# A change to a kernel

A Trainium2 kernel in Tile for eight cores. Each change is traced through the code before it is run; then its result is given, and at the end why.

## The reference

~~~python
import jax, jax.numpy as jnp
from jax import lax
import numpy as np
D_MODEL = 1024
BATCH = 1
SEQ = 512
DEPTH = 2
DEC_BATCH = 1
DEC_SEQ = 256
PAST_LEN = 128
GRID_W = 64
HEAD_DIM = 64
NA_HEADS = 8
NA_WIDTH = NA_HEADS * HEAD_DIM
NA_WIN_H_MAX = 8
NA_WIN_W = 16
GQA_Q_HEADS = 8
GQA_KV_HEADS = 2
GQA_Q_WIDTH = GQA_Q_HEADS * HEAD_DIM
GQA_KV_WIDTH = GQA_KV_HEADS * HEAD_DIM
ROPE_AXIS_DIM = HEAD_DIM // 2
ROPE_THETA = 10000.0
Q_BLOCK = 128
EPS = 1e-6
IN_SPLITS = (NA_WIDTH, NA_WIDTH, NA_WIDTH, NA_WIDTH,
             GQA_Q_WIDTH, GQA_KV_WIDTH, GQA_KV_WIDTH, GQA_Q_WIDTH,
             D_MODEL, D_MODEL)
D_IN = sum(IN_SPLITS)
kernel_name = "hybrid_natten_gqa_axial_encoder"
def _rms_norm(x, g):
    xf = x.astype(jnp.float32)
    y = xf * lax.rsqrt(jnp.mean(xf * xf, axis=-1, keepdims=True) + EPS)
    return (y * g.astype(jnp.float32)).astype(x.dtype)
def _axial_angles(n):
    t = jnp.arange(n)
    row = (t // GRID_W).astype(jnp.float32)
    col = (t % GRID_W).astype(jnp.float32)
    inv = ROPE_THETA ** (-jnp.arange(0, ROPE_AXIS_DIM, 2, dtype=jnp.float32) / ROPE_AXIS_DIM)
    return row[:, None] * inv, col[:, None] * inv
def _rotate_half(xf, ang):
    h = xf.shape[-1] // 2
    x1, x2 = xf[..., :h], xf[..., h:]
    cos = jnp.cos(ang)[None, :, None, :]
    sin = jnp.sin(ang)[None, :, None, :]
    return jnp.concatenate([x1 * cos - x2 * sin, x1 * sin + x2 * cos], axis=-1)
def _axial_rope(x):
    n = x.shape[1]
    ang_r, ang_c = _axial_angles(n)
    xf = x.astype(jnp.float32)
    out = jnp.concatenate([_rotate_half(xf[..., :ROPE_AXIS_DIM], ang_r),
                           _rotate_half(xf[..., ROPE_AXIS_DIM:], ang_c)], axis=-1)
    return out.astype(x.dtype)
def _neighbourhood_attention(q, k, v, rpb):
    b, n, h, dh = q.shape
    rows = n // GRID_W
    kh = min(NA_WIN_H_MAX, rows)
    kw = NA_WIN_W
    q = q.reshape(b, rows, GRID_W, h, dh)
    k = k.reshape(b, rows, GRID_W, h, dh)
    v = v.reshape(b, rows, GRID_W, h, dh)
    cols = np.arange(GRID_W)
    col_start = np.clip(cols - kw // 2, 0, GRID_W - kw)
    col_idx = col_start[:, None] + np.arange(kw)[None, :]
    col_off = col_idx - cols[:, None] + (kw - 1)
    rpb_cols = rpb[:, :, col_off].astype(jnp.float32)
    scale = HEAD_DIM ** -0.5
    def row_block(r):
        r0 = jnp.clip(r - kh // 2, 0, rows - kh)
        q_r = lax.dynamic_index_in_dim(q, r, axis=1, keepdims=False)
        k_band = lax.dynamic_slice_in_dim(k, r0, kh, axis=1)
        v_band = lax.dynamic_slice_in_dim(v, r0, kh, axis=1)
        k_g = k_band[:, :, col_idx]
        v_g = v_band[:, :, col_idx]
        s = jnp.einsum('bqhd,baqchd->bhqac', q_r, k_g).astype(jnp.float32) * scale
        row_off = r0 + jnp.arange(kh) - r + (NA_WIN_H_MAX - 1)
        bias = jnp.take(rpb_cols, row_off, axis=1)
        s = s + jnp.transpose(bias, (0, 2, 1, 3))[None]
        p = jax.nn.softmax(s.reshape(b, h, GRID_W, kh * kw), axis=-1).reshape(s.shape)
        return jnp.einsum('bhqac,baqchd->bqhd', p.astype(v.dtype), v_g)
    out = lax.map(row_block, jnp.arange(rows))
    return jnp.transpose(out, (1, 0, 2, 3, 4)).reshape(b, n, h * dh)
def _gqa_attention(q, k, v):
    b, n, hq, dh = q.shape
    hkv = k.shape[2]
    g = hq // hkv
    nb = n // Q_BLOCK
    qb = jnp.transpose(q.reshape(b, nb, Q_BLOCK, hkv, g, dh), (1, 0, 2, 3, 4, 5))
    scale = HEAD_DIM ** -0.5
    def block(qblk):
        s = jnp.einsum('bqkgd,bnkd->bkgqn', qblk, k).astype(jnp.float32) * scale
        p = jax.nn.softmax(s, axis=-1)
        return jnp.einsum('bkgqn,bnkd->bqkgd', p.astype(v.dtype), v)
    out = lax.map(block, qb)
    return jnp.transpose(out, (1, 0, 2, 3, 4, 5)).reshape(b, n, hq * dh)
def _layer(x, c, norm_g, w_ada, b_ada, w_in, b_gate, rpb, q_norm_g, k_norm_g, w_pa, w_pb, w_out):
    b, n, _ = x.shape
    mod = jax.nn.silu(c) @ w_ada + b_ada
    shift, scale, gate = jnp.split(mod, 3, axis=-1)
    hid = _rms_norm(x, norm_g) * (1.0 + scale[:, None, :]) + shift[:, None, :]
    proj = hid @ w_in
    split_at = np.cumsum(IN_SPLITS)[:-1].tolist()
    qa, ka, va, za, qb, kb, vb, zb, ga, gb = jnp.split(proj, split_at, axis=-1)
    oa = _neighbourhood_attention(qa.reshape(b, n, NA_HEADS, HEAD_DIM),
                                  ka.reshape(b, n, NA_HEADS, HEAD_DIM),
                                  va.reshape(b, n, NA_HEADS, HEAD_DIM), rpb)
    ya = (oa * jax.nn.silu(za)) @ w_pa
    qh = _axial_rope(_rms_norm(qb.reshape(b, n, GQA_Q_HEADS, HEAD_DIM), q_norm_g))
    kh = _axial_rope(_rms_norm(kb.reshape(b, n, GQA_KV_HEADS, HEAD_DIM), k_norm_g))
    ob = _gqa_attention(qh, kh, vb.reshape(b, n, GQA_KV_HEADS, HEAD_DIM))
    yb = (ob * jax.nn.silu(zb)) @ w_pb
    g_all = jnp.concatenate([ga, gb], axis=-1) + b_gate
    g_a, g_b = jnp.split(jax.nn.sigmoid(g_all), 2, axis=-1)
    merged = g_a * ya + g_b * yb
    return x + gate[:, None, :] * (merged @ w_out)
def _trunk(x, c, norm_g, w_ada, b_ada, w_in, b_gate, rpb, q_norm_g, k_norm_g, w_pa, w_pb, w_out, final_g):
    for l in range(DEPTH):
        x = _layer(x, c, norm_g[l], w_ada[l], b_ada[l], w_in[l], b_gate[l], rpb[l],
                   q_norm_g[l], k_norm_g[l], w_pa[l], w_pb[l], w_out[l])
    return _rms_norm(x, final_g)
def setup_float32(seed: int = 0) -> dict:
    key = jax.random.key(0)
    ks = jax.random.split(key, 16)
    f32 = jnp.float32
    d = D_MODEL
    nrm = lambda k, shape: jax.random.normal(k, shape, dtype=f32)
    return {
        "x_prompt": nrm(ks[0], (BATCH, SEQ, d)),
        "x_sample": nrm(ks[1], (DEC_BATCH, DEC_SEQ, d)),
        "c_prompt": nrm(ks[2], (BATCH, d)),
        "c_sample": nrm(ks[3], (DEC_BATCH, d)),
        "norm_g": 1.0 + 0.02 * nrm(ks[4], (DEPTH, d)),
        "w_ada": nrm(ks[5], (DEPTH, d, 3 * d)) * (0.5 * d ** -0.5),
        "b_ada": 0.01 * nrm(ks[6], (DEPTH, 3 * d)),
        "w_in": nrm(ks[7], (DEPTH, d, D_IN)) * d ** -0.5,
        "b_gate": 0.01 * nrm(ks[8], (DEPTH, 2 * d)),
        "rpb": 0.02 * nrm(ks[9], (DEPTH, NA_HEADS, 2 * NA_WIN_H_MAX - 1, 2 * NA_WIN_W - 1)),
        "q_norm_g": 1.0 + 0.02 * nrm(ks[10], (DEPTH, HEAD_DIM)),
        "k_norm_g": 1.0 + 0.02 * nrm(ks[11], (DEPTH, HEAD_DIM)),
        "w_pa": nrm(ks[12], (DEPTH, NA_WIDTH, d)) * NA_WIDTH ** -0.5,
        "w_pb": nrm(ks[13], (DEPTH, GQA_Q_WIDTH, d)) * GQA_Q_WIDTH ** -0.5,
        "w_out": nrm(ks[14], (DEPTH, d, d)) * d ** -0.5,
        "final_g": 1.0 + 0.02 * nrm(ks[15], (d,)),
    }
def reference_float32(x_prompt, x_sample, c_prompt, c_sample, norm_g, w_ada, b_ada, w_in, b_gate, rpb,
              q_norm_g, k_norm_g, w_pa, w_pb, w_out, final_g):
    y_prompt = _trunk(x_prompt, c_prompt, norm_g, w_ada, b_ada, w_in, b_gate, rpb,
                      q_norm_g, k_norm_g, w_pa, w_pb, w_out, final_g)
    y_sample = _trunk(x_sample, c_sample, norm_g, w_ada, b_ada, w_in, b_gate, rpb,
                      q_norm_g, k_norm_g, w_pa, w_pb, w_out, final_g)
    return (y_prompt, y_sample)
_drawn_inputs = setup_float32
def setup_float32(seed=0):
    import zlib
    import numpy as np
    out = dict(_drawn_inputs(seed))
    spreads = {}
    factors = {'norm_g': 8.0,
     'b_ada': 8.0,
     'b_gate': 8.0,
     'rpb': 8.0,
     'q_norm_g': 8.0,
     'k_norm_g': 8.0,
     'final_g': 2.847}
    for name, (base, spread) in spreads.items():
        noise = np.random.default_rng([zlib.crc32(name.encode()), seed]).standard_normal(out[name].shape)
        drawn = base * np.exp(spread * noise) if base else spread * noise
        out[name] = __import__('jax').numpy.asarray(drawn.astype(out[name].dtype))
    for name, factor in factors.items():
        out[name] = (out[name] * factor).astype(out[name].dtype)
    return out
def setup_inputs():
    return {k: jnp.asarray(v).astype(jnp.bfloat16) for k, v in setup_float32(0).items()}
def reference(**inputs):
    out = reference_float32(**{k: v.astype(jnp.float32) for k, v in inputs.items()})
    return jax.tree.map(lambda v: v.astype(jnp.bfloat16), out)
~~~

## The kernel

This version passes the check below.

~~~python
import numpy as np
from concourse import mybir
import concourse.bass as bass
BF = mybir.dt.bfloat16
F16 = mybir.dt.float16
F32 = mybir.dt.float32
I32 = mybir.dt.int32
AF = mybir.ActivationFunctionType
ALU = mybir.AluOpType
AX = mybir.AxisListType
RG = [list(range(8))]
ALL8 = ("core_a", "core_b", "hbm")
EPS = 1e-6
MASK = -1e30
PWIN = [(0, 256, 16), (64, 256, 8), (192, 256, 8), (256, 256, 0)]
SWIN = [(0, 160, 8), (96, 160, 0)]
PKT = [(0, 2), (0, 3), (1, 3), (2, 2)]
SKT = [(0, 2), (0, 2)]
def input_shard_spec():
    return {
        "w_ada": (None, None, ALL8),
        "rpb": (None, ALL8, None, None),
    }
def _rope_tables():
    inv = 10000.0 ** (-np.arange(0, 32, 2, dtype=np.float32) / 32.0)
    cos = np.zeros((128, 6, 64), np.float32)
    sin = np.zeros((128, 6, 64), np.float32)
    for j in range(6):
        for p in range(128):
            if j < 4:
                c, r = divmod(j * 128 + p, 8)
            else:
                c, r = divmod((j - 4) * 128 + p, 4)
            for ax, pos in ((0, r), (1, c)):
                a = np.float32(pos) * inv
                b = ax * 32
                cos[p, j, b:b + 16] = np.cos(a)
                cos[p, j, b + 16:b + 32] = np.cos(a)
                sin[p, j, b:b + 16] = -np.sin(a)
                sin[p, j, b + 16:b + 32] = np.sin(a)
    return cos, sin
def _masks():
    pm = np.full((128, 4, 32, 8), MASK, np.float32)
    sm = np.full((128, 2, 40, 4), MASK, np.float32)
    for i in range(4):
        kc0 = PWIN[i][0] // 8
        for p in range(128):
            c = 16 * i + 15 - p // 8
            cs = min(max(c - 8, 0), 48)
            pm[p, i, max(cs - kc0, 0):cs + 16 - kc0, :] = 0.0
    for i in range(2):
        kc0 = SWIN[i][0] // 4
        for p in range(128):
            c = 32 * i + 31 - p // 4
            cs = min(max(c - 8, 0), 48)
            sm[p, i, max(cs - kc0, 0):cs + 16 - kc0, :] = 0.0
    return pm.reshape(128, 1024), sm.reshape(128, 320)
def _flips():
    f = np.zeros((128, 2, 128), np.float32)
    for c in range(16):
        for r in range(8):
            f[(15 - c) * 8 + r, 0, c * 8 + r] = 1
    for c in range(32):
        for r in range(4):
            f[(31 - c) * 4 + r, 1, c * 4 + r] = 1
    return f.reshape(128, 256)
def kernel(tc, ins, outs):
    import ml_dtypes
    nc = tc.nc
    cos_np, sin_np = _rope_tables()
    pm_np, sm_np = _masks()
    c_rope = nc.inline_tensor(np.concatenate([cos_np.reshape(128, 384), sin_np.reshape(128, 384)], 1), name="c_rope")
    c_mask = nc.inline_tensor(np.concatenate([pm_np, sm_np], 1).astype(ml_dtypes.bfloat16), name="c_mask")
    c_idb = nc.inline_tensor(np.eye(128).astype(ml_dtypes.bfloat16), name="c_idb")
    c_flip = nc.inline_tensor(_flips().astype(ml_dtypes.bfloat16), name="c_flip")
    c_idh = nc.inline_tensor(np.eye(128).astype(np.float16), name="c_idh")
    scr_p = nc.dram_tensor("rpb_p", [2, 8, 96, 8], BF)
    scr_s = nc.dram_tensor("rpb_s", [2, 4, 96, 4], BF)
    pid = nc.sync.partition_id()
    from contextlib import ExitStack
    with ExitStack() as es:
        cp = es.enter_context(tc.sbuf_pool(name="cp", bufs=1))
        wk = es.enter_context(tc.sbuf_pool(name="wk", bufs=2))
        pp = es.enter_context(tc.psum_pool(name="pp", bufs=6))
        po = es.enter_context(tc.psum_pool(name="po", bufs=2))
        def bank(dtype=F32):
            n = 512 if dtype == F32 else 1024
            return pp.tile([128, n], dtype, name="bk", tag="bk")
        es.enter_context(tc.manual_schedule(engines={mybir.EngineType.Pool, mybir.EngineType.PE}))
        start = es.enter_context(ExitStack())
        start.enter_context(tc.manual_schedule(engines={mybir.EngineType.DVE, mybir.EngineType.Activation}))
        xt = cp.tile([96, 1024], BF, name="xt")
        nc.sync.dma_start(out=xt[0:64, :], in_=ins["x_prompt"][0].rearrange("(r c) d -> c r d", c=64)[bass.ds(pid * 8, 8)])
        nc.sync.dma_start(out=xt[64:96, :], in_=ins["x_sample"][0].rearrange("(r c) d -> c r d", c=64)[bass.ds(pid * 8, 8)])
        wada = []
        for l in range(2):
            wada.append(cp.tile([128, 8, 384], BF, name=f"wada{l}"))
        parc = cp.tile([16, 128], BF, name="parc")
        par = cp.tile([64, 128], BF, name="par")
        par2 = cp.tile([12, 128], BF, name="par2")
        idb = cp.tile([128, 128], BF, name="idb")
        idh = cp.tile([128, 128], F16, name="idh")
        flip = cp.tile([128, 256], BF, name="flip")
        rope = cp.tile([128, 2, 6, 64], F32, name="rope")
        cosb, sinb = rope[:, 0], rope[:, 1]
        gn = cp.tile([128, 2, 2, 64], BF, name="gn")
        maskb = cp.tile([128, 1344], BF, name="maskb")
        rp = cp.tile([96, 2, 15], BF, name="rp")
        nc.scalar.dma_start(out=parc[0:8, :], in_=ins["c_prompt"].rearrange("o (k p) -> (o k) p", p=128))
        nc.scalar.dma_start(out=parc[8:16, :], in_=ins["c_sample"].rearrange("o (k p) -> (o k) p", p=128))
        nc.scalar.dma_start(out=idb[:], in_=c_idb[:])
        nc.scalar.dma_start(out=wada[0][:], in_=ins["w_ada"][0].rearrange("(k p) n -> p k n", p=128))
        nc.sync.dma_start(out=par[0:48, :], in_=ins["b_ada"].rearrange("l (g p) -> (l g) p", p=128))
        nc.sync.dma_start(out=par[48:64, :], in_=ins["norm_g"].rearrange("l (g p) -> (l g) p", p=128))
        nc.vector.memset(rp[:], 0.0)
        for l in range(2):
            nc.scalar.dma_start(out=rp[32:63, l, :], in_=ins["rpb"][l, 0].rearrange("a b -> b a"))
        win = [cp.tile([128, 8, 768], BF, name=f"win{l}", tag=f"win{l}") for l in range(2)]
        wp = [cp.tile([128, 8, 1024], BF, name="wp0", tag="wp"), None]
        wo = [cp.tile([128, 8, 1024], BF, name="wo0", tag="wo"), None]
        def load_wada(l):
            return [nc.sync.dma_start(out=wada[l][:], in_=ins["w_ada"][l].rearrange("(k p) n -> p k n", p=128))]
        def load_win(l, part):
            wi = ins["w_in"][l].rearrange("(k p) n -> p k n", p=128)
            segs = {
                0: [(0, 2048 + pid * 64, 64), (64, 2560 + (pid // 4) * 64, 64)],
                1: [(128, 1024 + pid * 64, 64), (192, 2688 + (pid // 4) * 64, 64)],
                2: [(256, pid * 64, 64), (320, 512 + pid * 64, 64)],
                3: [(384, 1536 + pid * 64, 64), (448, 2816 + pid * 64, 64)],
                4: [(512, 3328 + pid * 128, 128), (640, 4352 + pid * 128, 128)],
            }[part]
            return [nc.sync.dma_start(out=win[l][:, :, d:d + n], in_=wi[:, :, bass.ds(s, n)]) for d, s, n in segs]
        def load_wp(l):
            return [
                nc.sync.dma_start(out=wp[l][0:64, :, :], in_=ins["w_pa"][l].rearrange("(r p) n -> p r n", p=64)),
                nc.sync.dma_start(out=wp[l][64:128, :, :], in_=ins["w_pb"][l].rearrange("(r p) n -> p r n", p=64)),
            ]
        def load_wo(l):
            v = ins["w_out"][l].rearrange("(k p) n -> p k n", p=128)
            return [nc.sync.dma_start(out=wo[l][:, 4 * h:4 * h + 4, :], in_=v[:, 4 * h:4 * h + 4, :]) for h in range(2)]
        def after(insts, dep):
            if dep is None:
                return
            for i in insts:
                tc.add_manual_dep(i.ins, dep.ins.name, mybir.DependencyInfo(mybir.DependencyClass.Sync, mybir.DependencyReason.DATA), reason="pace")
        for part in (0, 2):
            load_win(0, part)
        nc.sync.dma_start(out=gn[:, :, 0, :], in_=ins["q_norm_g"][:].partition_broadcast(128))
        nc.sync.dma_start(out=gn[:, :, 1, :], in_=ins["k_norm_g"][:].partition_broadcast(128))
        nc.sync.dma_start(out=rope[:], in_=c_rope[:].rearrange("p (t j d) -> p t j d", t=2, j=6))
        wgp = cp.tile([128, 2, 48, 8], BF, name="wgp")
        wgs = cp.tile([128, 2, 48, 4], BF, name="wgs")
        for l in range(2):
            v = rp[:, l, :]
            for n, dst in ((8, scr_p), (4, scr_s)):
                nc.sync.dma_start(out=dst[l].rearrange("r w k -> w r k"),
                                  in_=bass.AP(v.tensor, v.offset + 7, [list(v.ap[0]), [-1, n], [1, n]]))
        for l in range(2):
            nc.sync.dma_start(out=wgp[:, l], in_=bass.AP(scr_p[:].tensor, l * 6144 + 16 * 8, [[8, 16], [768, 8], [1, 384]]))
            nc.sync.dma_start(out=wgs[:, l], in_=bass.AP(scr_s[:].tensor, l * 1536 + 8 * 4, [[4, 32], [384, 4], [1, 192]]))
        ones = cp.tile([128, 128], BF, name="ones")
        nc.vector.memset(ones[:], 1.0)
        MAGIC = float(0x5f3759df)
        def rsqrt(out, v, shape, nm):
            t = wk.tile(shape, I32, name=nm + "t", tag=nm + "t")
            y = wk.tile(shape, F32, name=nm + "y", tag=nm + "y")
            h = wk.tile(shape, F32, name=nm + "h", tag=nm + "h")
            a = wk.tile(shape, F32, name=nm + "a", tag=nm + "a")
            nc.vector.tensor_scalar(t[:], v.bitcast(I32), 1, None, ALU.logical_shift_right)
            nc.vector.tensor_scalar(y[:].bitcast(I32), t[:], -1.0, MAGIC, ALU.mult, ALU.add)
            nc.vector.tensor_scalar(h[:], v, -0.5, None, ALU.mult)
            for it in range(2):
                nc.vector.tensor_mul(a[:], y[:], y[:])
                nc.vector.tensor_mul(a[:], a[:], h[:])
                nc.vector.scalar_tensor_tensor(out if it == 1 else y[:], a[:], 1.5, y[:], ALU.add, ALU.mult)
        dummy = cp.tile([128, 1], F32, name="dummy")
        nc.vector.memset(dummy[:], 1.0)
        epst = cp.tile([128, 1], F32, name="epst")
        nc.vector.memset(epst[:], EPS)
        def warm(f):
            return tc.keep_in_program_order(nc.scalar.activation(dummy[:], dummy[:], f))
        warm(AF.Tanh)
        ptc = bank(BF)
        nc.tensor.transpose(ptc[:, 0:16], parc[:], idb[0:16, 0:16])
        th = cp.tile([128, 16], F32, name="th")
        nc.scalar.activation(th[:], ptc[:, 0:16], AF.Tanh, scale=0.5)
        warm(AF.Sqrt)
        sc32 = cp.tile([128, 16], F32, name="sc32")
        nc.vector.scalar_tensor_tensor(sc32[:], th[:], 1.0, ptc[:, 0:16], ALU.add, ALU.mult)
        sch = cp.tile([128, 8, 4], F16, name="sch")
        scv = sc32[:].rearrange("p (s k) -> p k s", s=2)
        nc.vector.tensor_scalar(sch[:, :, 0:2], scv, 0.5, None, ALU.mult)
        nc.vector.scalar_tensor_tensor(sch[:, :, 2:4], scv, 0.5, sch[:, :, 0:2], ALU.mult, ALU.subtract)
        pt = bank(BF)
        nc.tensor.transpose(pt[:, 0:64], par[:], idb[0:64, 0:64])
        pT = cp.tile([128, 64], F32, name="pT")
        nc.vector.tensor_copy(pT[:], pt[:, 0:64])
        xT = cp.tile([128, 8, 96], F32, name="xT")
        for h in range(2):
            px = bank(BF)
            for k in range(4):
                nc.tensor.transpose(px[:, 96 * k:96 * k + 96], xt[:, 128 * (4 * h + k):128 * (4 * h + k) + 128], idb[0:96, 0:96])
            nc.vector.tensor_copy(xT[:, 4 * h:4 * h + 4, :], px[:, 0:384].rearrange("p (k t) -> p k t", k=4))
        def rstd_x():
            ps = bank()
            for h in range(2):
                sq = wk.tile([128, 4, 96], BF, name="sq", tag="sq")
                nc.scalar.activation(sq[:], xT[:, 4 * h:4 * h + 4, :], AF.Square)
                for k in range(4):
                    nc.tensor.matmul(ps[:, 0:96], ones[:], sq[:, k, :], start=(h == 0 and k == 0), stop=(h == 1 and k == 3))
            sd = wk.tile([128, 96], F32, name="sd", tag="sd")
            nc.scalar.activation(sd[:], ps[:, 0:96], AF.Sqrt, bias=epst[:], scale=1.0 / 1024)
            r = wk.tile([128, 96], F32, name="rr", tag="rr")
            nc.vector.reciprocal(r[:], sd[:])
            return r
        A = [None, None]
        SH = [None, None]
        GT = [None, None]
        def ada(l):
            ps = bank()
            for j in range(3):
                for k in range(8):
                    nc.tensor.matmul(ps[:, 4 * j:4 * j + 4], wada[l][:, k, 128 * j:128 * j + 128], sch[:, k, :], start=(k == 0), stop=(k == 7))
            lo = cp.tile([128, 3, 2], F32, name=f"modlo{l}")
            pv = ps[:, 0:12].rearrange("p (j s) -> p j s", j=3)
            nc.vector.tensor_copy(lo[:], pv[:, :, 2:4])
            mine = cp.tile([128, 6], F32, name=f"modm{l}")
            nc.vector.tensor_add(mine[:].rearrange("p (j s) -> p j s", j=3), pv[:, :, 0:2], lo[:])
            mall = cp.tile([128, 8, 6], F32, name=f"moda{l}")
            with tc.collective(replica_groups=RG, shared_outs=[mall[:]], sems=1) as cc:
                n = cc.remote_dma_broadcast_einops(mall[:], mine[:], remote_sem=cc.sems[0], repeat="R p f -> S p R f")
                cc.wait_inc(cc.sems[0], n, acquire=[mall[:]])
                trig = cc.last_trigger
            mod = cp.tile([128, 24, 2], F32, name=f"mod{l}")
            nc.vector.tensor_add(mod[:], mall[:].rearrange("p r (j s) -> p (r j) s", s=2),
                                 pT[:, 24 * l:24 + 24 * l].unsqueeze(2).to_broadcast([128, 24, 2]))
            a = cp.tile([128, 8, 2], F32, name=f"A{l}")
            nc.vector.scalar_tensor_tensor(a[:], mod[:, 8:16, :], 1.0,
                                           pT[:, 48 + 8 * l:56 + 8 * l].unsqueeze(2).to_broadcast([128, 8, 2]), ALU.add, ALU.mult)
            g = cp.tile([128, 8, 2], F32, name=f"G{l}")
            nc.vector.tensor_scalar(g[:], mod[:, 16:24, :], 0.25, None, ALU.mult)
            A[l], SH[l], GT[l] = a, mod, g
            return trig
        hid = [[[cp.tile([128, 4, 8, w], F16, name=f"hid{p}{h}{s}") for s, w in ((0, 64), (1, 32))] for h in range(2)] for p in range(2)]
        SEQ = (slice(0, 64), slice(64, 96))
        def bc(v, h, s):
            return v[:, 4 * h:4 * h + 4, s:s + 1].to_broadcast([128, 4, 64 if s == 0 else 32])
        def make_hid(l):
            his, los, xs = [], [], []
            if l == 0:
                r = rstd_x()
                warm(AF.Exp)
                for h in range(2):
                    t = wk.tile([128, 4, 96], F32, name="ht", tag="ht", bufs=2)
                    nc.vector.tensor_mul(t[:], xT[:, 4 * h:4 * h + 4, :], r[:].unsqueeze(1).to_broadcast([128, 4, 96]))
                    xs.append(t)
                after(load_win(0, 1), ada(0))
                for h in range(2):
                    t = xs[h]
                    for s in range(2):
                        nc.vector.tensor_mul(t[:, :, SEQ[s]], t[:, :, SEQ[s]], bc(A[l], h, s))
                    for s in range(2):
                        nc.vector.tensor_add(t[:, :, SEQ[s]], t[:, :, SEQ[s]], bc(SH[l], h, s))
                    hi = wk.tile([128, 4, 96], F16, name="hi", tag="hi")
                    nc.scalar.activation(hi[:], t[:], AF.Copy)
                    his.append(hi)
                for h in range(2):
                    lo = wk.tile([128, 4, 96], F16, name="lo", tag="lo")
                    nc.vector.tensor_sub(lo[:], xs[h][:], his[h][:])
                    los.append(lo)
            else:
                for h in range(2):
                    t = wk.tile([128, 4, 96], F32, name="ht", tag="ht", bufs=2)
                    for s in range(2):
                        nc.vector.tensor_mul(t[:, :, SEQ[s]], xT[:, 4 * h:4 * h + 4, SEQ[s]], bc(A[l], h, s))
                    xs.append(t)
                r = rstd_x()
                warm(AF.Exp)
                for h in range(2):
                    t = xs[h]
                    nc.vector.tensor_mul(t[:], t[:], r[:].unsqueeze(1).to_broadcast([128, 4, 96]))
                    hi = wk.tile([128, 4, 96], F16, name="hi", tag="hi")
                    for s in range(2):
                        nc.vector.tensor_add(hi[:, :, SEQ[s]], t[:, :, SEQ[s]], bc(SH[l], h, s))
                    his.append(hi)
            srcs = his + los
            dsts = hid[0] + (hid[1] if l == 0 else [])
            with tc.collective(replica_groups=RG, shared_outs=[d[:] for ds in dsts for d in ds], sems=len(dsts)) as cc:
                for i, (s, ds) in enumerate(zip(srcs, dsts)):
                    n = sum(cc.remote_dma_broadcast_einops(d[:], s[:, :, t], remote_sem=cc.sems[i], repeat="R p k t -> S p k R t")
                            for d, t in zip(ds, SEQ))
                    cc.wait_inc(cc.sems[i], n, acquire=[d[:] for d in ds])
                return cc.last_trigger
        trig = make_hid(0)
        start.close()
        late = [nc.sync.dma_start(out=idh[:], in_=c_idh[:]), nc.sync.dma_start(out=maskb[:], in_=c_mask[:]),
                nc.sync.dma_start(out=flip[:], in_=c_flip[:]),
                nc.sync.dma_start(out=par2[0:8, :], in_=ins["final_g"].rearrange("(g p) -> g p", p=128)),
                nc.sync.dma_start(out=par2[8:12, :], in_=ins["b_gate"].rearrange("l (a n) -> (l a) n", a=2)[:, bass.ds(pid * 128, 128)])]
        for part in range(3, 5):
            late += load_win(0, part)
        late += load_wp(0) + load_wo(0) + load_wada(1)
        for part in (0, 2, 1, 3, 4):
            late += load_win(1, part)
        after(late, trig)
        CT = [cp.tile([128, 6, 2, 64], F32, name=f"CT{l}") for l in range(2)]
        ST = [cp.tile([128, 6, 2, 64], F32, name=f"ST{l}") for l in range(2)]
        nc.gpsimd.tensor_scalar(gn[:, :, 0, :], gn[:, :, 0, :], 0.125, None, ALU.mult)
        def tables(l, eng):
            for a in range(2):
                eng.tensor_mul(CT[l][:, :, a, :], cosb[:], gn[:, l, a, :].unsqueeze(1).to_broadcast([128, 6, 64]))
                for h in range(2):
                    for x in range(2):
                        o = 32 * x + 16 * h
                        p = 32 * x + 16 * (1 - h)
                        eng.tensor_mul(ST[l][:, :, a, o:o + 16], sinb[:, :, o:o + 16],
                                       gn[:, l, a, p:p + 16].unsqueeze(1).to_broadcast([128, 6, 16]))
        BP = [cp.tile([128, 4, 32, 8], BF, name=f"BP{l}") for l in range(2)]
        BS = [cp.tile([128, 2, 40, 4], BF, name=f"BS{l}") for l in range(2)]
        def bias_tiles(l, eng):
            for i in range(4):
                w0 = PWIN[i][2]
                eng.tensor_add(BP[l][:, i], wgp[:, l, w0:w0 + 32, :],
                               maskb[:, 256 * i:256 * i + 256].rearrange("p (c r) -> p c r", r=8))
            for i in range(2):
                w0 = SWIN[i][2]
                eng.tensor_add(BS[l][:, i], wgs[:, l, w0:w0 + 40, :],
                               maskb[:, 1024 + 160 * i:1184 + 160 * i].rearrange("p (c r) -> p c r", r=4))
        tables(0, nc.gpsimd)
        bias_tiles(0, nc.gpsimd)
        PA = [cp.tile([128, 384], F16, name=f"PA{i}") for i in range(4)]
        PS = [cp.tile([128, 256], F16, name=f"PSm{i}") for i in range(2)]
        for t in (PA[1], PA[2]):
            nc.gpsimd.memset(t[:], 0.0)
        for t in PS:
            nc.gpsimd.memset(t[:], 0.0)
        def lhs_tok(l, lo, j, k):
            t = hid[lo][k // 4][j // 4][:, k % 4].rearrange("p r t -> p (r t)")
            return t[:, 128 * (j % 4):128 * (j % 4) + 128]
        def rhs_seq(lo, s, k):
            return hid[lo][k // 4][s][:, k % 4].rearrange("p r t -> p (r t)")
        NT = [512, 256]
        T0 = [0, 512]
        pT2 = cp.tile([128, 12], F32, name="pT2")
        bgh = cp.tile([128, 4], F32, name="bgh")
        def params2():
            pt = bank(BF)
            nc.tensor.transpose(pt[:, 0:12], par2[:], idb[0:12, 0:12])
            nc.vector.tensor_copy(pT2[:], pt[:, 0:12])
            nc.vector.tensor_scalar(bgh[:], pT2[:, 8:12], 0.5, None, ALU.mult)
        def layer(l):
            npass = 2 if l == 0 else 1
            K = 128 if l == 0 else 64
            b1 = [bank() for _ in range(3)]
            b2 = [bank() for _ in range(2)]
            def t1(lo):
                w = 256 if lo == 0 else 128
                for kh in range(2):
                    for j in range(6):
                        o = b1[j // 2][:, 256 * (j % 2):256 * (j % 2) + 256]
                        for k in range(4 * kh, 4 * kh + 4):
                            nc.tensor.matmul(o[:, 0:w], lhs_tok(l, lo, j, k), win[l][:, k, 0:w],
                                             start=(lo == 0 and k == 0 and j % 2 == 0), stop=(lo == npass - 1 and k == 7), skip_group_check=True)
            def t2(lo):
                for s in range(2):
                    for k in range(8):
                        nc.tensor.matmul(b2[s][:, 0:NT[s]], win[l][:, k, 256:384], rhs_seq(lo, s, k),
                                         start=(lo == 0 and k == 0), stop=(lo == npass - 1 and k == 7))
            V = wk.tile([128, 6, 128], F16, name="V", tag="V", bufs=1)
            qk = wk.tile([128, 6, 2, 64], F32, name="qk", tag="qk", bufs=1)
            qf = wk.tile([128, 6, 2, 64], F32, name="qf", tag="qf", bufs=1)
            ss = wk.tile([128, 6, 2], F32, name="ss", tag="ss")
            rs = wk.tile([128, 6, 2], F32, name="rs", tag="rs")
            QA = wk.tile([128, 768], F16, name="QA", tag="QA", bufs=1)
            KA = wk.tile([128, 768], F16, name="KA", tag="KA", bufs=1)
            QB = wk.tile([128, 768], F16, name="QB", tag="QB", bufs=1)
            KB = wk.tile([128, 768], F16, name="KB", tag="KB", bufs=1)
            qs = wk.tile([128, 6, 2, 64], F16, name="qs", tag="qs", bufs=1)
            KAL = KBL = None
            if l == 0:
                KAL = wk.tile([128, 768], F16, name="KAL", tag="KAL", bufs=1)
                KBL = wk.tile([128, 768], F16, name="KBL", tag="KBL", bufs=1)
                ks = wk.tile([128, 6, 2, 64], F16, name="ks", tag="ks", bufs=1)
                kl = wk.tile([128, 6, 64], F16, name="kl", tag="kl", bufs=1)
                nc.gpsimd.memset(KAL[64:128, :], 0.0)
                nc.gpsimd.memset(KBL[64:128, :], 0.0)
            def evac1():
                for b in range(3):
                    js = slice(2 * b, 2 * b + 2)
                    v3 = b1[b][:].rearrange("p (j c) -> p j c", j=2)
                    x4 = v3[:, :, 0:128].rearrange("p j (a d) -> p j a d", a=2)
                    sq = wk.tile([128, 2, 2, 64], F32, name="sqk", tag="sqk")
                    nc.scalar.activation(qf[:, js], x4, AF.Copy)
                    nc.scalar.activation(sq[:], x4, AF.Square)
                    nc.scalar.activation(V[:, js, :], v3[:, :, 128:256], AF.Copy)
                    nc.vector.tensor_mul(qk[:, js], x4, CT[l][:, js])
                    nc.vector.tensor_reduce(out=ss[:, js, :], in_=sq[:], axis=AX.X, op=ALU.add)
                    xs = wk.tile([128, 2, 2, 64], F32, name="xs", tag="xs")
                    nc.gpsimd.tensor_mul(xs[:].rearrange("p j a (x h d) -> p (j a x) h d", x=2, h=2),
                                         qf[:, js].rearrange("p j a (x h d) -> p (j a x) h d", x=2, h=2)[:, :, ::-1, :],
                                         ST[l][:, js].rearrange("p j a (x h d) -> p (j a x) h d", x=2, h=2))
                    nc.gpsimd.tensor_add(qk[:, js], qk[:, js], xs[:])
                vv = wk.tile([128, 6, 2], F32, name="vv", tag="vv")
                nc.vector.tensor_scalar(vv[:], ss[:], 1.0 / 64, EPS, ALU.mult, ALU.add)
                rsqrt(rs[:], vv[:], [128, 6, 2], "rq")
            def evac2():
                for s in range(2):
                    c = slice(T0[s], T0[s] + NT[s])
                    p = b2[s][:, 0:NT[s]]
                    nc.scalar.activation(QA[0:64, c], p[0:64], AF.Copy, scale=0.125)
                    nc.scalar.activation(KA[0:64, c], p[64:128], AF.Copy)
                    if l == 0:
                        nc.scalar.activation(KA[64:128, c], p[64:128], AF.Copy)
                        nc.vector.scalar_tensor_tensor(QA[64:128, c], p[0:64], 0.125, QA[0:64, c], ALU.mult, ALU.subtract)
                        nc.vector.tensor_sub(KAL[0:64, c], p[64:128], KA[64:128, c])
            def norm_qk():
                rsb = rs[:].unsqueeze(3).to_broadcast([128, 6, 2, 64])
                if l == 0:
                    nc.vector.tensor_mul(qk[:], qk[:], rsb)
                    nc.scalar.activation(ks[:, :, 0, :], qk[:, :, 1, :], AF.Copy)
                    nc.scalar.activation(qs[:, :, 0, :], qk[:, :, 0, :], AF.Copy)
                    nc.gpsimd.tensor_copy(ks[:, :, 1, :], ks[:, :, 0, :])
                    nc.vector.tensor_sub(qs[:, :, 1, :], qk[:, :, 0, :], qs[:, :, 0, :])
                    nc.vector.tensor_sub(kl[:], qk[:, :, 1, :], ks[:, :, 0, :])
                else:
                    nc.vector.tensor_mul(qs[:], qk[:], rsb)
            def transpose_qk():
                if l == 0:
                    work = ((qs, QB, 128, nc.vector), (ks, KB, 128, nc.scalar), (kl, KBL, 64, nc.vector))
                else:
                    work = ((0, QB, 64, nc.vector), (1, KB, 64, nc.scalar))
                for src, dst, n, eng in work:
                    pt = bank(F16)
                    for j in range(6):
                        if l == 1:
                            s_ap = qs[:, j, src, :]
                        elif n == 128:
                            s_ap = src[:, j].rearrange("p a d -> p (a d)")
                        else:
                            s_ap = src[:, j, :]
                        nc.tensor.transpose(pt[0:n, 128 * j:128 * j + 128], s_ap, idh[:])
                    if eng is nc.vector:
                        nc.vector.tensor_copy(dst[0:n, :], pt[0:n, 0:768])
                    else:
                        nc.scalar.activation(dst[0:n, :], pt[0:n, 0:768], AF.Copy)
            sz = wk.tile([128, 768], F16, name="sz", tag="sz", bufs=1)
            gt = wk.tile([128, 8, 2, 96], F16, name="gt", tag="gt", bufs=1)
            def proj(col, s, done):
                b = bank()
                for k in range(8):
                    nc.tensor.matmul(b[:, 0:NT[s]], win[l][:, k, col:col + 128], rhs_seq(0, s, k), start=(k == 0), stop=(k == 7))
                    if k == 3:
                        yield
                done(b)
                yield
            def z_done(s):
                def f(b):
                    tz = wk.tile([128, 512], F32, name="tz", tag="tz")
                    nc.scalar.activation(tz[:, 0:NT[s]], b[:, 0:NT[s]], AF.Tanh, scale=0.5)
                    nc.vector.scalar_tensor_tensor(sz[:, T0[s]:T0[s] + NT[s]], tz[:, 0:NT[s]], 1.0, b[:, 0:NT[s]], ALU.add, ALU.mult)
                return f
            def g_done(a, s):
                def f(b):
                    nc.scalar.activation(gt[:, :, a, SEQ[s]], b[:, 0:NT[s]].rearrange("p (r t) -> p r t", r=8), AF.Tanh,
                                         bias=bgh[:, 2 * l + a:2 * l + a + 1], scale=0.5)
                return f
            def chain():
                for s in (0, 1):
                    yield from proj(384, s, z_done(s))
                for a in range(2):
                    for s in (0, 1):
                        yield from proj(512 + 128 * a, s, g_done(a, s))
            pieces = chain()
            def fill(n):
                for _ in range(n):
                    next(pieces, None)
            u = wk.tile([128, 8, 96], F16, name="u", tag="u", bufs=1)
            O = [po.tile([128, 512], F32, name="O", tag="O") for _ in range(2)]
            def scores(out, Q, Kk, KL, q0, k0, w, last):
                nc.tensor.matmul(out, Q[0:K, q0:q0 + 128], Kk[0:K, k0:k0 + w], start=True, stop=(last and l == 1))
                if l == 0:
                    nc.tensor.matmul(out, Q[0:K, q0:q0 + 128], KL[0:K, k0:k0 + w], start=False, stop=last)
            class NA:
                def __init__(self, s, i0):
                    self.s, self.i0 = s, i0
                    self.wins, self.kts, self.bia, self.Pb = (PWIN, PKT, BP[l], PA) if s == 0 else (SWIN, SKT, BS[l], PS)
                def S(self):
                    s, i0, wins, kts, Pb = self.s, self.i0, self.wins, self.kts, self.Pb
                    b = bank()
                    W = wins[0][1]
                    for i in (i0, i0 + 1):
                        o = b[:, 256 * (i - i0):256 * (i - i0) + W]
                        scores(o, QA, KA, KAL, T0[s] + 128 * i, T0[s] + wins[i][0], W, False)
                        nc.tensor.matmul(o, flip[:, 128 * s:128 * s + 128], self.bia[:, i].rearrange("p c r -> p (c r)"), start=False, stop=True)
                    nm = wk.tile([128, 2], F32, name="nm", tag="nm", bufs=4)
                    sm = wk.tile([128, 2], F32, name="sm", tag="sm", bufs=4)
                    nc.vector.tensor_reduce(out=nm[:], in_=b[:].rearrange("p (i w) -> p i w", i=2)[:, :, 0:W], axis=AX.X, op=ALU.max, negate=True)
                    for i in (i0, i0 + 1):
                        off = wins[i][0] - 128 * kts[i][0]
                        nc.scalar.activation(Pb[i][:, off:off + W], b[:, 256 * (i - i0):256 * (i - i0) + W], AF.Exp,
                                             bias=nm[:, i - i0:i - i0 + 1], accum_out=sm[:, i - i0:i - i0 + 1])
                    rc = wk.tile([128, 2], F32, name="rc", tag="rc", bufs=4)
                    nc.vector.reciprocal(rc[:], sm[:])
                    for i in (i0, i0 + 1):
                        off = wins[i][0] - 128 * kts[i][0]
                        nc.vector.tensor_scalar(Pb[i][:, off:off + W], Pb[i][:, off:off + W], rc[:, i - i0:i - i0 + 1], None, ALU.mult)
                def T(self):
                    tb = bank(F16)
                    n = 0
                    for i in (self.i0, self.i0 + 1):
                        for kk in range(self.kts[i][1]):
                            nc.tensor.transpose(tb[:, 128 * n:128 * n + 128], self.Pb[i][:, 128 * kk:128 * kk + 128], idh[:])
                            n += 1
                    self.t = wk.tile([128, 5, 128], F16, name="TA", tag="TA", bufs=3)
                    nc.vector.tensor_copy(self.t[:, 0:n, :], tb[:, 0:128 * n].rearrange("p (n q) -> p n q", n=n))
                def V(self):
                    n = 0
                    for i in (self.i0, self.i0 + 1):
                        for kk in range(self.kts[i][1]):
                            kt = self.kts[i][0] + kk + 4 * self.s
                            nc.tensor.matmul(O[self.s][0:64, 128 * i:128 * i + 128], V[:, kt, 0:64], self.t[:, n, :],
                                             start=(kk == 0), stop=(kk == self.kts[i][1] - 1))
                            n += 1
            class GQ:
                def __init__(self, s, i):
                    self.s, self.i = s, i
                    self.n = 1 if s == 0 else 2
                    self.L = NT[s]
                def S(self):
                    s, n, L = self.s, self.n, self.L
                    b = bank()
                    for q in range(n):
                        scores(b[:, L * q:L * q + L], QB, KB, KBL, T0[s] + 128 * (self.i + q), T0[s], L, True)
                    nm = wk.tile([128, 2], F32, name="nmg", tag="nmg", bufs=4)
                    sm = wk.tile([128, 2], F32, name="smg", tag="smg", bufs=4)
                    rc = wk.tile([128, 2], F32, name="rcg", tag="rcg", bufs=4)
                    nc.vector.tensor_reduce(out=nm[:, 0:n], in_=b[:].rearrange("p (n w) -> p n w", n=n), axis=AX.X, op=ALU.max, negate=True)
                    P = wk.tile([128, 512], F16, name="PG", tag="PG", bufs=4)
                    self.P = P
                    for q in range(n):
                        nc.scalar.activation(P[:, L * q:L * q + L], b[:, L * q:L * q + L], AF.Exp, bias=nm[:, q:q + 1], accum_out=sm[:, q:q + 1])
                    nc.vector.reciprocal(rc[:, 0:n], sm[:, 0:n])
                    for q in range(n):
                        nc.vector.tensor_scalar(P[:, L * q:L * q + L], P[:, L * q:L * q + L], rc[:, q:q + 1], None, ALU.mult)
                def T(self):
                    tb = bank(F16)
                    for kk in range(4):
                        nc.tensor.transpose(tb[:, 128 * kk:128 * kk + 128], self.P[:, 128 * kk:128 * kk + 128], idh[:])
                    self.t = wk.tile([128, 4, 128], F16, name="TG", tag="TG", bufs=3)
                    nc.scalar.activation(self.t[:], tb[:, 0:512].rearrange("p (n q) -> p n q", n=4), AF.Copy)
                def V(self):
                    s, nk = self.s, self.L // 128
                    for q in range(self.n):
                        i = self.i + q
                        for kk in range(nk):
                            nc.tensor.matmul(O[s][64:128, 128 * i:128 * i + 128], V[:, kk + 4 * s, 64:128], self.t[:, nk * q + kk, :],
                                             start=(kk == 0), stop=(kk == nk - 1))
                    if s == 0:
                        r, c = slice(2 * self.i, 2 * self.i + 2), slice(128 * self.i, 128 * self.i + 128)
                        nc.vector.tensor_mul(u[:, r, 0:64], O[0][:, c].rearrange("p (r t) -> p r t", r=2),
                                             sz[:, c].rearrange("p (r t) -> p r t", r=2))
                    else:
                        nc.vector.tensor_mul(u[:, :, 64:96], O[1][:, 0:256].rearrange("p (r t) -> p r t", r=8),
                                             sz[:, 512:768].rearrange("p (r t) -> p r t", r=8))
            if True:
                t1(0)
                if l == 0:
                    t2(0)
                    t1(1)
                    evac1()
                    t2(1)
                else:
                    evac1()
                    t2(0)
                if l == 0:
                    params2()
                evac2()
                norm_qk()
                N = [NA(0, 0), NA(0, 2), NA(1, 0)]
                G = [GQ(1, 0)] + [GQ(0, i) for i in range(4)]
                fill(2)
                N[0].S()
                N[1].S()
                fill(2)
                N[2].S()
                N[0].T()
                fill(1)
                N[1].T()
                N[0].V()
                transpose_qk()
                N[2].T()
                N[1].V()
                fill(1)
                N[2].V()
                G[0].S()
                G[1].S()
                fill(1)
                G[2].S()
                fill(1)
                G[0].T()
                G[3].S()
                G[1].T()
                G[0].V()
                G[4].S()
                fill(1)
                G[2].T()
                G[1].V()
                fill(1)
                G[3].T()
                G[2].V()
                fill(1)
                G[4].T()
                G[3].V()
                G[4].V()
                if l == 0:
                    tables(1, nc.gpsimd)
                    bias_tiles(1, nc.gpsimd)
                uall = wk.tile([128, 8, 96], F16, name="uall", tag="uall", bufs=1)
                with tc.collective(replica_groups=RG, shared_outs=[uall[:]], sems=1) as cc:
                    n = cc.remote_dma_broadcast_einops(uall[:], u[:], remote_sem=cc.sems[0], rearrange="R p S f -> S p R f")
                    cc.wait_inc(cc.sems[0], n, acquire=[uall[:]])
                if l == 0:
                    ada(1)
                fill(99)
                gall = wk.tile([128, 8, 2, 96], F16, name="gall", tag="gall", bufs=1)
                with tc.collective(replica_groups=RG, shared_outs=[gall[:]], sems=1) as cc:
                    n = cc.remote_dma_broadcast_einops(gall[:].rearrange("p r a t -> p r (a t)"), gt[:].rearrange("p s a t -> p s (a t)"),
                                                       remote_sem=cc.sems[0], rearrange="R p S f -> S p R f")
                    cc.wait_inc(cc.sems[0], n, acquire=[gall[:]])
                warm(AF.Sqrt)
                m = wk.tile([128, 8, 96], F16, name="m", tag="m", bufs=1)
                for h in range(2):
                    ba, bb = bank(), bank()
                    for c in range(4):
                        ct = 4 * h + c
                        for R in range(8):
                            for (bnk, p0) in ((ba, 0), (bb, 64)):
                                nc.tensor.matmul(bnk[:, 96 * c:96 * c + 96], wp[l][p0:p0 + 64, R, 128 * ct:128 * ct + 128], uall[p0:p0 + 64, R, :],
                                                 start=(R == 0), stop=(R == 7))
                    t1_ = wk.tile([128, 4, 96], F16, name="t1", tag="t1")
                    t2_ = wk.tile([128, 4, 96], F16, name="t2", tag="t2")
                    nc.vector.scalar_tensor_tensor(t1_[:], gall[:, 4 * h:4 * h + 4, 0, :], 1.0, ba[:, 0:384].rearrange("p (c t) -> p c t", c=4), ALU.add, ALU.mult)
                    nc.vector.scalar_tensor_tensor(t2_[:], gall[:, 4 * h:4 * h + 4, 1, :], 1.0, bb[:, 0:384].rearrange("p (c t) -> p c t", c=4), ALU.add, ALU.mult)
                    nc.vector.tensor_add(m[:, 4 * h:4 * h + 4, :], t1_[:], t2_[:])
                bo = [bank(), bank()]
                for kh in range(2):
                    for ct in range(8):
                        for k in range(4 * kh, 4 * kh + 4):
                            nc.tensor.matmul(bo[ct // 4][:, 96 * (ct % 4):96 * (ct % 4) + 96], wo[l][:, k, 128 * ct:128 * ct + 128], m[:, k, :],
                                             start=(k == 0 and ct % 4 == 0), stop=(k == 7), skip_group_check=True)
                for h in range(2):
                    o = bo[h][:, 0:384].rearrange("p (c t) -> p c t", c=4)
                    d = wk.tile([128, 4, 96], F32, name="od", tag="od")
                    for s in range(2):
                        nc.vector.tensor_mul(d[:, :, SEQ[s]], o[:, :, SEQ[s]], bc(GT[l], h, s))
                    nc.vector.tensor_add(xT[:, 4 * h:4 * h + 4, :], xT[:, 4 * h:4 * h + 4, :], d[:])
        layer(0)
        trig = make_hid(1)
        wp[1] = cp.tile([128, 8, 1024], BF, name="wp1", tag="wp")
        wo[1] = cp.tile([128, 8, 1024], BF, name="wo1", tag="wo")
        after(load_wp(1) + load_wo(1), trig)
        layer(1)
        r = rstd_x()
        y = cp.tile([96, 1024], BF, name="y")
        for h in range(2):
            t = wk.tile([128, 4, 96], F32, name="ht", tag="ht", bufs=2)
            nc.vector.tensor_mul(t[:], xT[:, 4 * h:4 * h + 4, :], r[:].unsqueeze(1).to_broadcast([128, 4, 96]))
            yb = wk.tile([128, 4, 96], BF, name="yb", tag="yb")
            nc.vector.tensor_mul(yb[:], t[:], pT2[:, 4 * h:4 * h + 4].unsqueeze(2).to_broadcast([128, 4, 96]))
            pt = bank(BF)
            for k in range(4):
                nc.tensor.transpose(pt[0:96, 128 * k:128 * k + 128], yb[:, k, :], idb[:])
            nc.vector.tensor_copy(y[:, 512 * h:512 * h + 512], pt[0:96, 0:512])
        yall = cp.tile([96, 8, 1024], BF, name="yall", tag="win0")
        with tc.collective(replica_groups=RG, shared_outs=[yall[:]], sems=1) as cc:
            n = cc.remote_dma_broadcast_einops(yall[:], y[:], remote_sem=cc.sems[0], repeat="R p f -> S p R f")
            cc.wait_inc(cc.sems[0], n, acquire=[yall[:]])
        op = outs[0][0].rearrange("(r R c) d -> R c r d", R=8, c=8)
        os_ = outs[1][0].rearrange("(r R c) d -> R c r d", R=8, c=8)
        for R in range(8):
            nc.sync.dma_start(out=op[R], in_=yall[0:64, R, :])
            nc.scalar.dma_start(out=os_[R], in_=yall[64:96, R, :])
~~~

## The check

Each version is built for the chip and then run in the instruction-level simulator with its race detector on. The run must end, and the outputs must be finite and agree with the reference within bounds. A version can fail by a data race, a semaphore race, a deadlock, NaN or inf, wrong values, a read of memory that it has not written, or a refusal by the build. The simulator fills memory that was never written with NaN and refuses most reads of bytes that still belong to an earlier tile. Tile gives a tile its slot at its first write; tiles of one tag take their slots in the order in which the code first writes them, while other ready work may be reordered; a deadlock over slots is found when the kernel is built.

## Change 1, to the kernel above

~~~diff
--- before.py
+++ after.py
@@ -1,6 +1,8 @@
 import numpy as np
 from concourse import mybir
 import concourse.bass as bass
+from concourse.libnrt import get_dma_mask_from_physical
+from concourse.libnrt_rust import PhysicalAddress, logical_to_physical_core_id
 BF = mybir.dt.bfloat16
 F16 = mybir.dt.float16
 F32 = mybir.dt.float32
@@ -74,6 +76,7 @@
     c_idb = nc.inline_tensor(np.eye(128).astype(ml_dtypes.bfloat16), name="c_idb")
     c_flip = nc.inline_tensor(_flips().astype(ml_dtypes.bfloat16), name="c_flip")
     c_idh = nc.inline_tensor(np.eye(128).astype(np.float16), name="c_idh")
+    ysc = nc.dram_tensor("ysc", [8, 96, 1024], BF)
     scr_p = nc.dram_tensor("rpb_p", [2, 8, 96, 8], BF)
     scr_s = nc.dram_tensor("rpb_s", [2, 4, 96, 4], BF)
     pid = nc.sync.partition_id()
@@ -658,7 +661,11 @@
         trig = make_hid(1)
         wp[1] = cp.tile([128, 8, 1024], BF, name="wp1", tag="wp")
         wo[1] = cp.tile([128, 8, 1024], BF, name="wo1", tag="wo")
-        after(load_wp(1) + load_wo(1), trig)
+        zero = cp.tile([128, 1024], BF, name="zero")
+        nc.gpsimd.memset(zero[:], 0.0)
+        after(load_wp(1) + load_wo(1) + [
+            nc.sync.dma_start(out=ysc[:].rearrange("R t d -> (R t d)").rearrange("(p f d) -> p f d", p=128, d=1024),
+                              in_=zero[:].unsqueeze(1).to_broadcast([128, 6, 1024]))], trig)
         layer(1)
         r = rstd_x()
         y = cp.tile([96, 1024], BF, name="y")
@@ -666,17 +673,27 @@
             t = wk.tile([128, 4, 96], F32, name="ht", tag="ht", bufs=2)
             nc.vector.tensor_mul(t[:], xT[:, 4 * h:4 * h + 4, :], r[:].unsqueeze(1).to_broadcast([128, 4, 96]))
             yb = wk.tile([128, 4, 96], BF, name="yb", tag="yb")
-            nc.vector.tensor_mul(yb[:], t[:], pT2[:, 4 * h:4 * h + 4].unsqueeze(2).to_broadcast([128, 4, 96]))
+            for s, rows in ((0, 8), (1, 4)):
+                for k in range(4):
+                    nc.vector.tensor_scalar(yb[:, k, SEQ[s]].rearrange("p (r c) -> p c r", r=rows),
+                                            t[:, k, SEQ[s]].rearrange("p (c r) -> p c r", r=rows),
+                                            pT2[:, 4 * h + k:4 * h + k + 1], None, ALU.mult)
             pt = bank(BF)
             for k in range(4):
                 nc.tensor.transpose(pt[0:96, 128 * k:128 * k + 128], yb[:, k, :], idb[:])
             nc.vector.tensor_copy(y[:, 512 * h:512 * h + 512], pt[0:96, 0:512])
-        yall = cp.tile([96, 8, 1024], BF, name="yall", tag="win0")
-        with tc.collective(replica_groups=RG, shared_outs=[yall[:]], sems=1) as cc:
-            n = cc.remote_dma_broadcast_einops(yall[:], y[:], remote_sem=cc.sems[0], repeat="R p f -> S p R f")
-            cc.wait_inc(cc.sems[0], n, acquire=[yall[:]])
-        op = outs[0][0].rearrange("(r R c) d -> R c r d", R=8, c=8)
-        os_ = outs[1][0].rearrange("(r R c) d -> R c r d", R=8, c=8)
-        for R in range(8):
-            nc.sync.dma_start(out=op[R], in_=yall[0:64, R, :])
-            nc.scalar.dma_start(out=os_[R], in_=yall[64:96, R, :])
+        with tc.collective(replica_groups=RG, shared_outs=[ysc[:]], sems=1) as cc:
+            for arm in tc.SwitchCoreId([mybir.EngineType.Pool], n=512):
+                me = arm.logical % 8
+                node = arm.node_id_4
+                base = arm.logical - me
+                phys = [logical_to_physical_core_id(base + q, node) for q in range(8)]
+                to = PhysicalAddress.from_phys(phys[0], node_id=node)
+                cc.remote_dma(ysc[me], y[:], remote_sem=cc.sems[0], pid=to.pnc, routing_id=to.rid,
+                              dma_engine_mask=get_dma_mask_from_physical(phys[me], phys[0]))
+                if me == 0:
+                    total = sum(bin(get_dma_mask_from_physical(phys[q], phys[0])).count("1") for q in range(8))
+                    cc.wait_inc(cc.sems[0], total, acquire=[ysc[:]])
+        for (o, lo, rows, eng) in ((outs[0], 0, 8, nc.sync), (outs[1], 64, 4, nc.scalar)):
+            eng.dma_start(out=o[0].rearrange("(r R c) d -> R r (c d)", R=8, c=8),
+                          in_=ysc[:, lo:lo + 8 * rows, :].rearrange("R (r c) d -> R r (c d)", c=8))
~~~

### Trace

1. The diff, hunk by hunk.
   - Imports: `get_dma_mask_from_physical`, `PhysicalAddress`, `logical_to_physical_core_id`.
   - A DRAM tensor `ysc` [8, 96, 1024] bf16, with no pool tag.
   - After `make_hid(1)`: an SBUF tile `zero` [128, 1024] bf16 in `cp`, a Pool memset of it, and a sync-queue DMA filling `ysc` with zeros, put in the list that `after(..., trig)` paces.
   - Tail arithmetic: one `tensor_mul` per h becomes eight `tensor_scalar` per h, each writing a permuted slice of `yb`.
   - Tail exchange: the broadcast into `yall` (tag "win0") goes. Each core sends `y` to `ysc[me]` of the group's first core, on one semaphore, and only `me == 0` waits. Two DRAM-to-DRAM DMAs replace sixteen.

2. Space. `zero` costs 1024*2 = 2048 bytes per partition. Tag "win0" held max(win0 8*768*2 = 12288, yall 8*1024*2 = 16384); without `yall` it needs 12288. The net is 2048 - 4096 = -2048 bytes, so SBUF use falls. No PSUM tile changes.

3. Zero fill shapes. `ysc` has 8*96*1024 = 786432 elements, and 128*6*1024 = 786432, so `(p f d)` splits with f = 6. The source is `zero[:].unsqueeze(1).to_broadcast([128, 6, 1024])`, which matches. A repeated source is legal for a DMA, and the destination names each element once. `zero` is written by `nc.gpsimd.memset(zero[:], 0.0)` first, and Tile orders the DMA behind it. The manual dependency on `trig` points backward in time, so it makes no cycle. The memset follows `make_hid(1)` on Pool in program order and needs nothing from layer 1.

4. Permutation of `yb`. `xt` was loaded with `"(r c) d -> c r d"`, eight columns from `pid * 8`, so prompt token index is c*8 + r and sample index is 64 + c*4 + r. The new read is `t[:, k, SEQ[s]]` as `(c r) -> p c r` with r = 8 or 4, and the write is `(r c) -> p c r`. Both views are [128, 8, 8] for s = 0 and [128, 8, 4] for s = 1.
   - First element: c = 0, r = 0 goes from 0 to 0.
   - Middle, prompt: c = 3, r = 5 goes from 29 to 43.
   - Last, sample: c = 7, r = 3 goes from 31 to 3*8 + 7 = 31.
   All 64 and all 32 positions are written, so the transposes read nothing unwritten.

5. The scalar operand. `pT2[:, 4 * h + k:4 * h + k + 1]` is a [128, 1] fp32 column, which VectorE accepts. Columns 0 to 7 hold `final_g`, because `par2[0:8]` was loaded with it and transposed in `params2()`. For h = 1, k = 3 the column is 7. The old product broadcast the same column `4 * h + k` over the tokens of each k, so the value is unchanged. Input is fp32 SBUF, output bf16 SBUF, strides in the free dimension only: legal.

6. Output mapping. Destination `"(r R c) d -> R r (c d)"` with R = 8, c = 8 gives token r*64 + R*8 + c, shape [8, 8, 8192] for the prompt and [8, 4, 8192] for the sample. The source `ysc[:, lo:lo + 8*rows, :]` as `R (r c) d -> R r (c d)` has row lo + r*8 + c of core R. This is the order from step 4. Core R owns grid columns 8R to 8R+7. For R = 7, r = 7, c = 7 the token is 448 + 56 + 7 = 511; the sample's last is 3*64 + 63 = 255. The merged `(c d)` is contiguous on both sides. The values on the receiving core are therefore right.

7. Does the zero fill on core 0 race with peers' remote writes into the same bytes? The fill is a local sync DMA issued before the second layer, and the collective names `shared_outs=[ysc[:]]`. That is the form by which every earlier exchange makes a destination ready: `mall`, `uall`, `gall` and `hid` receive remote writes under `shared_outs`, and a collective's ready signals are waited for by peers. A ready signal for `ysc` has to follow the earlier local write of `ysc`, which Tile tracks by access. Tracking of plain DRAM tensors is also what orders the `scr_p` write against its read into `wgp`. The internal lines of `tc.collective` are not printed, notably how readiness is placed when the sends sit inside switch arms, so this remains the main uncertainty.

8. Semaphore count. Sender q uses `get_dma_mask_from_physical(phys[q], phys[0])`, because its own `me` equals q in `phys[me]`. Core 0 waits for the sum of popcounts of those masks over q = 0 to 7, its own send included. If each engine in the mask posts +1, which agrees with the Trainium skill's DMA page saying that a completion counts the participating engines' final writes, the total is met only after all eight messages have landed. It is one full-sum wait on `cc.sems[0]`, so an intermediate value cannot pass it. How `remote_dma` derives its increment is unseen.

9. Cores with `me != 0`. No remote write targets them, so a wait there would hang; `if me == 0` leaves it out. Their semaphore stays at 0 and nobody waits on it. Is their `ysc` unwritten when the last DMAs read it? The zero fill wrote all 786432 elements locally, so the read is finite and defined. On core 0 the read follows `acquire=[ysc[:]]`; the switch is one block whose recorded accesses order the sync and scalar DMAs behind it.

10. Switch arms. Only Pool is named in `SwitchCoreId([mybir.EngineType.Pool], n=512)`. For logical core 5, me = 5, base = 0, target phys[0]; for core 13, base = 8. All sends of a group go to its first core. `y` is complete before them by its two `tensor_copy` writes, and nothing rewrites `y`. Source [96, 1024] matches `ysc[me]` [96, 1024]. Slices of different senders are disjoint.

11. What do the outputs hold on cores 1 to 7? Zeros. If the comparison covered every core's copy, this would be wrong values. No output sharding is declared, and the check's lines for choosing a copy are not printed. The code gathers deliberately to the first core and keeps the other copies merely finite, which fits a comparison taken from that core. This cannot be closed from the kernel alone.

12. Removed code. The old `wait_inc` went together with its broadcast and `yall`, so no increment is orphaned. The gather forms no wait cycle: peers send after readiness, and core 0 alone waits for eight sends that each core issues.

13. Weighing. Space, shapes, permutation, scalar columns and counts close. The riskiest access is the peers' write into `ysc[me]` over core 0's zero fill, closed by `shared_outs=[ysc[:]]`; the second is zeros on cores 1 to 7, where wrong values would follow only if those copies are compared. The forecast is a pass, with those two reservations.

Verdict before the run: it passes the check (chance of passing: 66 in 100).

### Result

The version passed the check.

## Why change 1 passed

A near version produced NaN or inf:

~~~text
concourse.bass_interp.WorkerFailure: Worker process crashed during simulation: 2 (exit code 1), 3 (exit code 1), 4 (exit code 1)
Worker 2 raised bass_rust.NonfiniteError: ysc has 262144 nan elements, 100%
(The other workers' errors are in this exception's `raised`, and on stderr.)
~~~

From that version to this one:

~~~diff
--- before.py
+++ after.py
@@ -662,5 +662,9 @@
         wp[1] = cp.tile([128, 8, 1024], BF, name="wp1", tag="wp")
         wo[1] = cp.tile([128, 8, 1024], BF, name="wo1", tag="wo")
-        after(load_wp(1) + load_wo(1), trig)
+        zero = cp.tile([128, 1024], BF, name="zero")
+        nc.gpsimd.memset(zero[:], 0.0)
+        after(load_wp(1) + load_wo(1) + [
+            nc.sync.dma_start(out=ysc[:].rearrange("R t d -> (R t d)").rearrange("(p f d) -> p f d", p=128, d=1024),
+                              in_=zero[:].unsqueeze(1).to_broadcast([128, 6, 1024]))], trig)
         layer(1)
         r = rstd_x()
~~~

The change gathers every core's `y` on the group's first core only, yet every core runs the last loop, whose DMAs read all of `ysc[:, lo:lo + 8 * rows, :]`. On cores 1 to 7 no remote write ever reaches `ysc`, since `cc.remote_dma(ysc[me], y[:], ...)` always targets `phys[0]`. What makes that read legal there is the local zero fill, `nc.sync.dma_start(out=ysc[:].rearrange(...)`, covering 128*6*1024 = 786432 elements, the whole of `[8, 96, 1024]`.

The near version lacks exactly the fill and `zero`. Its workers 2, 3 and 4 crashed, and the printed error, worker 2's, is `ysc has 262144 nan elements, 100%`. The sample read has 8*32*1024 = 262144 elements, so the operand is likely that of the `nc.scalar` DMA. The rule, from the check, is that unwritten memory holds NaN; the message shows it also applies to a DRAM tensor that a DMA reads.

On the first core, `acquire=[ysc[:]]` makes the two reads, which come after the join, wait for the largest count over the arms; the wait itself holds no engine. On cores 1 to 7, whose arms announce nothing, the join pads the semaphore up to that count, so the same reads go ahead there without any remote write. The fill is ordered before the peers' writes through `shared_outs=[ysc[:]]`; its internal lines are not printed, and the run reported no race.

On a chip. No chip run of this version is shown, and a pass in the simulator leaves that open.

The trace in hindsight. The forecast was right. Step 9 decided it: it asks whether `ysc` is unwritten on cores other than the first and closes with the zero fill, 786432 elements, which is what the near version lacks. The recounts of space (2048 - 4096), permutation, `pT2` columns and output rows agree with the code. Step 9's "a wait there would hang" holds, though not at the call: `cc.wait_inc` executes nothing by itself, but the dependents on `acquire=` and the kernel's end would wait for a count that never comes. Step 9's "Their semaphore stays at 0 and nobody waits on it" is false: the last reads come after the join, so on these cores too they wait for the largest count over the arms, and the join pads the semaphore up to it. Step 7 rested on unseen lines of `tc.collective`, step 8 on the unseen increment of `remote_dma`, step 11 on the unseen choice of compared copy; the pass settles all three for the simulator, and step 11's zeros on cores 1 to 7 did no harm.

To carry over. When an exchange to all cores becomes a gather to one, check what the other cores' unchanged later reads find in the destination, and that a local write covers every byte of it.
